# A change to a kernel

A Trainium2 kernel in raw Bass. Each change is traced through the code before it is run; then its result is given, and at the end why.

## The inputs

From the reference program:

~~~python
D_MODEL = 1024
BATCH = 1
SEQ = 512
DEPTH = 1
GRID_W = 64
D_CONV = 512
CONV_K = 31
NA_HEADS = 8
NA_HEAD_DIM = 64
D_NA = NA_HEADS * NA_HEAD_DIM
D_IN = 2 * D_CONV + 3 * D_NA
D_MIX = D_CONV + D_NA
WIN_H = 8
WIN_W = 16
QB = WIN_W
KBW = 2 * WIN_W
N_COL_BLOCKS = GRID_W // QB
N_EXPERTS = 32
TOP_K = 4
D_FF = D_MODEL
SWIGLU_LIMIT = 7.0
SWIGLU_ALPHA = 1.702
MOE_BLOCK = 128
EPS = 1e-5
kernel_name = "hybrid_conformer_conv_natten2d_moe_encoder"
_drawn_inputs = setup_inputs
def setup_inputs(seed: int = 0) -> dict:
    key = jax.random.key(seed)
    ks = jax.random.split(key, 22)
    def nrm(k, shape, scale):
        return jax.random.normal(k, shape, jnp.float32) * scale
    return {
        "x": nrm(ks[0], (BATCH, SEQ, D_MODEL), 1.0),
        "g_mix": 1.0 + nrm(ks[1], (DEPTH, D_MODEL), 0.02),
        "w_in": nrm(ks[2], (DEPTH, D_MODEL, D_IN), D_MODEL ** -0.5),
        "b_in": nrm(ks[3], (DEPTH, D_IN), 0.01),
        "conv_w": nrm(ks[4], (DEPTH, CONV_K, D_CONV), CONV_K ** -0.5),
        "conv_b": nrm(ks[5], (DEPTH, D_CONV), 0.01),
        "ln_g": 1.0 + nrm(ks[6], (DEPTH, D_CONV), 0.02),
        "ln_b": nrm(ks[7], (DEPTH, D_CONV), 0.01),
        "rpb": nrm(ks[8], (DEPTH, NA_HEADS, 2 * WIN_H - 1, 2 * WIN_W - 1), 0.02),
        "w_out": nrm(ks[9], (DEPTH, D_MIX, D_MODEL), D_MIX ** -0.5),
        "b_out": nrm(ks[10], (DEPTH, D_MODEL), 0.01),
        "g_ffn": 1.0 + nrm(ks[11], (DEPTH, D_MODEL), 0.02),
        "w_router": nrm(ks[12], (DEPTH, D_MODEL, N_EXPERTS), D_MODEL ** -0.5),
        "b_router": nrm(ks[13], (DEPTH, N_EXPERTS), 0.01),
        "w_gate": nrm(ks[14], (DEPTH, N_EXPERTS, D_MODEL, D_FF), D_MODEL ** -0.5),
        "b_gate": nrm(ks[15], (DEPTH, N_EXPERTS, D_FF), 0.01),
        "w_up": nrm(ks[16], (DEPTH, N_EXPERTS, D_MODEL, D_FF), D_MODEL ** -0.5),
        "b_up": nrm(ks[17], (DEPTH, N_EXPERTS, D_FF), 0.01),
        "w_down": nrm(ks[18], (DEPTH, N_EXPERTS, D_FF, D_MODEL), D_FF ** -0.5),
        "b_down": nrm(ks[19], (DEPTH, N_EXPERTS, D_MODEL), 0.01),
        "g_final": 1.0 + nrm(ks[20], (D_MODEL,), 0.02),
    }
def setup_inputs(seed=0):
    import zlib
    import numpy as np
    out = dict(_drawn_inputs(seed))
    spreads = {}
    factors = {'ln_b': 4.794,
     'rpb': 4.608,
     'b_gate': 8.0,
     'b_up': 8.0,
     'b_down': 8.0,
     'g_final': 8.702,
     'b_in': 2.667}
    for name, (base, spread) in spreads.items():
        noise = np.random.default_rng([zlib.crc32(name.encode()), seed]).standard_normal(out[name].shape)
        drawn = base * np.exp(spread * noise) if base else spread * noise
        out[name] = __import__('jax').numpy.asarray(drawn.astype(out[name].dtype))
    for name, factor in factors.items():
        out[name] = (out[name] * factor).astype(out[name].dtype)
    return out
~~~

## The kernel

This version passes the check below. Parts that the changes do not touch are left out, as marked.

~~~python
import numpy as np
import concourse.bass as bass
from concourse import mybir
from contextlib import ExitStack
F32 = mybir.dt.float32
F32R = mybir.dt.float32r
BF16 = mybir.dt.bfloat16
I32 = mybir.dt.int32
U32 = mybir.dt.uint32
ALU = mybir.AluOpType
ACT = mybir.ActivationFunctionType
AX = mybir.AxisListType
P = 128
SEQ, D_MODEL = 512, 1024
GRID_W, N_ROWS = 64, 8
QB = 16
NQ = GRID_W // QB
D_CONV, CONV_K = 512, 31
PAD = CONV_K // 2
HEADS, HEAD_DIM = 8, 64
WIN_H, WIN_W = 8, 16
N_EXPERTS, TOP_K, D_FF = 32, 4, 1024
EPS = 1e-5
SWIGLU_LIMIT, SWIGLU_ALPHA = 7.0, 1.702
NEG = 1e30
KD = D_MODEL // P
CC = D_CONV // P
HALF = D_MODEL // 2
RPB_H, RPB_W = 2 * WIN_H - 1, 2 * WIN_W - 1
RPB_PITCH = 64
RUN = WIN_H * RPB_PITCH
CAP = 112
EXTRA = (SEQ - 1) // CAP
MAX_OVERFLOW = (SEQ * TOP_K - 1) // CAP
N_BLOCKS = N_EXPERTS + MAX_OVERFLOW
COLS = N_BLOCKS + 2 - N_BLOCKS % 2
NJ = NQ * TOP_K
UNITS = 7
PIECES, PIECE = 12, 2048
HIGH_RING = 4
AHEAD = HIGH_RING - 1
POOL_PIECES = (11,)
DVE_PIECES = [i for i in range(PIECES) if i not in POOL_PIECES]
def encoder_kernel(nc, x, g_mix, w_in, b_in, conv_w, conv_b, ln_g, ln_b, rpb, w_out, b_out,
# ... lines 45 to 47 left out
    with ctx:
        def sb(name, shape, dt=F32):
            return ctx.enter_context(nc.sbuf_tensor(name, shape, dt))
        def sem(name):
            return ctx.enter_context(nc.semaphore(name))
        rpb_pad = nc.dram_tensor("rpb_pad", [QB, HEADS * RPB_H + 1, RPB_PITCH], F32, kind="Internal").ap()
        xn2_rows = nc.dram_tensor("xn2_rows", [SEQ, D_MODEL], F32, kind="Internal").ap()
        y_rows = nc.dram_tensor("y_rows", [N_BLOCKS * CAP, D_MODEL], F32, kind="Internal").ap()
        free = [-(-nc.sbuf_base // 64) * 64]
        def area(name, shape, dt=F32):
            at = free[0]
            align = 32
            size = int(np.prod(shape[1:])) * (2 if dt == BF16 else 4)
            free[0] = at + -(-size // align) * align
            return nc.alloc_sbuf_tensor_at(name, shape, dt, offset=at), at
        def sb(name, shape, dt=F32):
            return area(name, shape, dt)[0]
        def over(name, at, word, shape, dt=F32R):
            return nc.alloc_sbuf_tensor_at(name, shape, dt, offset=at + 4 * word)
# ... lines 67 to 78 left out
        w_low = [over(f"w_low{i}", *piece_at[i], [P, PIECE]) for i in range(PIECES)]
        bias_gu = over("bias_gu", a_at, 0, [P, D_MODEL])
        bias_d = over("bias_d", a_at, 1024, [P, D_MODEL])
        xT_high = over("xT_high", k_at, 0, [P, KD, CAP])
        xT_low = over("xT_low", k_at, 1024, [P, KD, CAP])
# ... lines 84 to 89 left out
        before = area_m[:, 1792:1920]
        def unit(s):
            return ring[:, s, :].rearrange("p (k f) -> p k f", k=KD)
# ... lines 93 to 102 left out
        sg = area_v[:, 0:1024].rearrange("p (b t) -> p b t", b=2)
        stage = area_m[:, 0:1024].rearrange("p (s q) -> p s q", s=8)
        raw_bias = area_m[:, 2048:3072].rearrange("p (b t) -> p b t", b=2)
        mask = area_m[:, 3072:3072 + 896]
# ... lines 107 to 122 left out
        y_sb = area_m[:, 1024:2048]
        bias_stage = area_v[:, 0:1024]
        down_stage = area_q[:, 1024:2048]
        g_lim = area_t[0:CAP, 0:1024].rearrange("p (b f) -> p b f", b=2)
        g_silu = area_t[0:CAP, 1024:2048].rearrange("p (b f) -> p b f", b=2)
# ... lines 128 to 144 left out
        first_slot, pos_i, slot = (over(name, t_at, 2048 + NJ * i, [P, NJ], I32)
                                   for i, name in enumerate(("first_slot", "pos_i", "slot")))
        ovf_exp = over("ovf_exp", t_at, 2048 + 3 * NJ, [1, MAX_OVERFLOW], I32)
        e_idx, rank, first_j, extra_j, is_extra, blk, pos, tmp_j = (area_q[:, NJ * i:NJ * (i + 1)] for i in range(8))
# ... lines 149 to 176 left out
        bank = [ctx.enter_context(nc.psum_tensor(f"bank{i}", [P, 512], F32)) for i in range(8)]
# ... lines 178 to 253 left out
        overflow_ready = sem("overflow_ready")
        xg_loaded = sem("xg_loaded")
        xg_transposed = sem("xg_transposed")
        high_ready = sem("high_ready")
# ... lines 258 to 261 left out
        bias_rows_loaded = sem("bias_rows_loaded")
        bias_high = sem("bias_high")
        bias_split = sem("bias_split")
        xT_high_ready = sem("xT_high_ready")
        xT_low_ready = sem("xT_low_ready")
        g_limited = sem("g_limited")
        g_sig_ready = sem("g_sig_ready")
        g_silu_ready = sem("g_silu_ready")
        u_limited = sem("u_limited")
        h_tok_ready = sem("h_tok_ready")
        h_transposed = sem("h_transposed")
        hT_high_ready = sem("hT_high_ready")
        hT_low_ready = sem("hT_low_ready")
        y_ready = sem("y_ready")
        y_stored = sem("y_stored")
        y_back = [sem(f"y_back{n}") for n in range(NQ)]
        combined = sem("combined")
        ss3_ready = sem("ss3_ready")
        final_ready = sem("final_ready")
        out_stored = sem("out_stored")
        def row_bcast(ap, n, offset=0):
            return bass.AP(ap.tensor, ap.offset + offset, [[0, P], [1, n]])
        def by_block(ap):
            return ap[0].rearrange("(r n c) d -> n r c d", r=N_ROWS, c=QB)
        x_blocks, out_blocks = by_block(x), by_block(out)
        win_v = w_in[0].rearrange("(k p) f -> p k f", p=P)
        wout_v = w_out[0].rearrange("(k p) f -> p k f", p=P)
        wg_v, wu_v, wd_v = (w[0].rearrange("e (k p) f -> e p k f", p=P) for w in (w_gate, w_up, w_down))
        def piece_src(i, e):
            if i < 8:
                mat, half, ks = (wg_v, wu_v)[i // 2 % 2], i // 4, i % 2
                return mat[e, :, 4 * ks:4 * ks + 4, half * HALF:(half + 1) * HALF]
            return wd_v[e, :, 2 * (i - 8):2 * (i - 8) + 2, :]
        def wait_low(eng, b, i):
            if i in POOL_PIECES:
                eng.wait_ge(low_last, len(POOL_PIECES) * b + POOL_PIECES.index(i) + 1)
            else:
                eng.wait_ge(low_ready, len(DVE_PIECES) * b + DVE_PIECES.index(i) + 1)
        def keys_of(n):
            return max(n - 1, 0), min(n + 2, NQ)
        def table_of(n, hd):
            if n == 0:
                return T_edge[:, hd, 0, :]
            if n == NQ - 1:
                return T_edge[:, hd, 1, :]
            return T_mid[:, hd, :]
        OUT_BANKS, T_BANKS = (2, 4), (0, 1, 3)
        PROJECT_AT = {10: (0, 0), 11: (1, 0), 13: (0, 1), 15: (1, 1)}
        RESIDUAL_AT = (14, 16)
        steps = [(n, hd) for n in range(NQ) for hd in range(HEADS)]
        NS = len(steps)
        block = ctx.enter_context(nc.Block())
        @block.sync
        def _(sp):
            for n in range(NQ):
                sp.dma_start(h[:, n, :], x_blocks[n]).then_inc(x_loaded[n], 16)
            sp.dma_start(stage[0:20, 0, :], b_in[0].rearrange("(c p) -> c p", p=P)).then_inc(stage_loaded, 16)
            sp.dma_start(stage[0:CONV_K * CC, 1, :],
                         conv_w[0].rearrange("k (c p) -> (k c) p", p=P)).then_inc(stage_loaded, 16)
            for i, col in enumerate((1, 0, 2, 3, 4)):
                sp.dma_start(unit(1 + i), win_v[:, :, col * HALF:(col + 1) * HALF]).then_inc(win_loaded[i], 16)
            sp.wait_ge(rpb_tile_loaded, 16)
            for c in range(QB):
                sp.dma_start(rpb_pad[c], rpb_tile[:, :]).then_inc(rpb_stored, 16)
            sp.wait_ge(rpb_stored, 16 * QB)
            copy_size = (HEADS * RPB_H + 1) * RPB_PITCH
            for pair in range(HEADS // 2):
                if pair:
                    sp.wait_ge(tables_ready, 6 * pair)
                for r in range(N_ROWS):
                    start = (2 * pair * RPB_H + WIN_H - 1 - r) * RPB_PITCH + QB - 1
                    src = bass.AP(rpb_pad.tensor, rpb_pad.offset + start,
                                  [[copy_size - 1, QB], [RPB_H * RPB_PITCH, 2], [1, RUN]])
                    sp.dma_start(raw_bias[r * QB:(r + 1) * QB, :, :], src).then_inc(raw_loaded, 16)
            spare = y_rows[N_EXPERTS * CAP:, :].rearrange("(p i) (j f) -> p (i j) f", p=CAP, f=D_MODEL)
            sp.wait_ge(zeros_ready, 1)
            sp.dma_start(spare, zeros[0:CAP].unsqueeze(1).to_broadcast([CAP, spare.shape[1], spare.shape[2]])).then_inc(y_stored, 16)
            sp.wait_ge(y_stored, 16)
            sp.dma_start(unit(6), wout_v[:, :, 0:HALF]).then_inc(wout_loaded, 16)
            sp.wait_ge(proj_done, 8)
            sp.dma_start(unit(1), wout_v[:, :, HALF:]).then_inc(wout_loaded, 16)
            def load(i, e):
                src = piece_src(i, e)
                sp.dma_start(w_raw[i][:, :].rearrange("p (k f) -> p k f", f=src.shape[2]), src).then_inc(raw_piece[i], 16)
            load(0, 0)
            load(1, 0)
            for g, i in ((12, 2), (16, 4), (20, 6)):
                sp.wait_ge(proj_done, g)
                load(i, 0)
                load(i + 1, 0)
            sp.wait_ge(wout_done, 2 * NQ)
            load(8, 0)
            load(9, 0)
            sp.wait_ge(overflow_ready, 2)
            load(10, 0)
            sp.wait_ge(xn2_stored, 16 * NQ)
            sp.wait_ge(xn2_transposed, 2 * NQ)
            load(11, 0)
            def weights(b, e):
                for i in range(PIECES):
                    sp.wait_ge(piece_used, PIECES * (b - 1) + i + 1)
                    load(i, e)
            with sp.Fori(1, N_EXPERTS) as b:
                weights(b, b)
            trips = sp.value_load(n_ovf[0:1, 0:1], min_val=0, max_val=MAX_OVERFLOW)
            with sp.If(trips > 0):
                with sp.Fori(N_EXPERTS, trips + N_EXPERTS) as b:
                    e = sp.value_load(ovf_exp[0:1, bass.ds(b - N_EXPERTS, 1)], min_val=0, max_val=N_EXPERTS - 1)
                    weights(b, e)
            for n in range(NQ):
                sp.wait_ge(final_ready, n + 1)
                sp.dma_start(out_blocks[n], y_tok[:, n * TOP_K, :]).then_inc(out_stored, 16)
            sp.wait_ge(out_stored, 16 * NQ)
        @block.gpsimd
        def _(pool):
            g = nc.gpsimd
            g.memset(minus_half[:, :], -0.5).then_inc(consts_ready, 1)
            g.memset(ident[:, :], 0.0).then_inc(consts_ready, 1)
            g.memset(ones_b[:, :], 1.0).then_inc(consts_ready, 1)
            g.memset(before, 1.0).then_inc(consts_ready, 1)
            g.memset(mean_w[:, :], 1.0 / D_CONV).then_inc(consts_ready, 1)
            g.memset(eps_col[:, :], EPS).then_inc(consts_ready, 1)
            pool.wait_ge(consts_ready, 6)
            g.affine_select(out=ident[:, :], in_=ident[:, :], compare_op=ALU.not_equal, fill=1.0,
                            base=0, pattern=[[-1, P]], channel_multiplier=1).then_inc(consts_ready, 1)
            g.affine_select(out=before, in_=before, compare_op=ALU.is_gt, fill=0.0,
                            base=0, pattern=[[1, P]], channel_multiplier=-1).then_inc(consts_ready, 1)
            g.memset(zeros, 0.0).then_inc(zeros_ready, 1)
            g.memset(rpb_tile[:, :], 0.0).then_inc(rpb_zeroed, 1)
            g.iota(iota_i[:, :], [[QB, 3], [0, N_ROWS], [1, QB]], base=0, channel_multiplier=0).then_inc(iotas_ready, 1)
            pool.wait_ge(consts_ready, 8)
            g.tensor_copy(before_b[:, :], before).then_inc(consts_ready, 1)
            g.iota(p_int[:, 0:1], [[0, 1]], base=0, channel_multiplier=1).then_inc(iotas_ready, 1)
            g.iota(iota_f[:, :], [[1, 128]], base=0, channel_multiplier=0,
                   allow_small_or_imprecise_dtypes=True).then_inc(iotas_ready, 1)
            g.iota(tok_id[:, :], [[P, NQ]], base=0, channel_multiplier=1,
                   allow_small_or_imprecise_dtypes=True).then_inc(iotas_ready, 1)
            g.iota(thresholds[:, :], [[CAP, EXTRA]], base=CAP, channel_multiplier=0,
                   allow_small_or_imprecise_dtypes=True).then_inc(iotas_ready, 1)
            g.memset(area_u[:, :], 0.0).then_inc(upad_zeroed, 1)
            pool.wait_ge(rpb_zeroed, 1)
            pool.dma_start(rpb_tile[0:HEADS * RPB_H, QB:QB + RPB_W],
                           rpb[0].rearrange("h a b -> (h a) b")).then_inc(rpb_tile_loaded, 16)
            def rstd_of(i, ready):
                g.tensor_scalar(ms[:, i:i + 1], ss[:, i:i + 1], 1.0 / D_MODEL, EPS, ALU.mult, ALU.add).then_inc(ms_ready, 1)
                pool.wait_ge(ms_ready, i + 1)
                g.tensor_tensor(rstd[:, i:i + 1], ms[:, i:i + 1], minus_half[:, :], ALU.pow).then_inc(rstd_ready, 1)
            for n in range(NQ):
                pool.wait_ge(ss_ready, n + 1)
                rstd_of(n, ss_ready)
            pool.wait_ge(bout_loaded, 16)
            for n in range(NQ):
                pool.wait_ge(xn_ready, n + 1)
                g.tensor_tensor(h[:, n, :], h[:, n, :], bout_row, ALU.add).then_inc(xb_ready, 1)
            pool.wait_ge(mask_step, 13)
            for hd in range(HEADS):
                pool.wait_ge(raw_loaded, 16 * N_ROWS * (hd // 2 + 1))
                raw = raw_bias[:, hd % 2, :].rearrange("p (r w) -> p r w", r=N_ROWS)
                for kind, (dst, m0, m1, o) in enumerate(((T_mid[:, hd, :], 0, 3, 0), (T_edge[:, hd, 0, :], 1, 3, 384),
                                                         (T_edge[:, hd, 1, :], 0, 2, 640))):
                    w = (m1 - m0) * P
                    src = raw[:, :, m0 * QB:m1 * QB].rearrange("p r (m c) -> p m r c", c=QB)
                    g.tensor_tensor(dst.rearrange("p (m r c) -> p m r c", r=N_ROWS, c=QB), src,
                                    mask[:, o:o + w].rearrange("p (m r c) -> p m r c", r=N_ROWS, c=QB),
                                    ALU.add).then_inc(tables_ready, 1)
            for c in range(CC):
                pool.wait_ge(ln_rs_ready, 1)
                g.tensor_tensor(mixedT[:, c, :], mixedT[:, c, :], ln_rs, ALU.mult).then_inc(ln_scaled, 1)
            for c in range(CC):
                pool.wait_ge(silu_sig_ready, c + 1)
                g.tensor_scalar(mixedT[:, c, :], mixedT[:, c, :], colT[:, 24 + c:25 + c], colT[:, 28 + c:29 + c],
                                ALU.mult, ALU.add).then_inc(ln_affine, 1)
                pool.wait_ge(ln_affine, c + 1)
                by_blocks = convT_out[c].rearrange("p (n r q) -> p n r q", n=NQ, q=QB)
                g.tensor_tensor(by_blocks, mixedT[:, c, :].rearrange("p (r n q) -> p n r q", n=NQ, q=QB),
                                by_blocks, ALU.mult).then_inc(silu_ready, 1)
            for n in range(NQ):
                pool.wait_ge(ss2_ready, n + 1)
                rstd_of(NQ + n, ss2_ready)
            def gather(b):
                g.tensor_copy(tok_now[:, :], tok_tab[:, bass.ds(b, 1)])
                pool.drain()
                g.indirect_dma_start(out=xg[0:CAP, :], out_offset=None, in_=xn2_rows,
                                     in_offset=bass.IndirectOffsetOnAxis(ap=tok_now[:, 0:1], axis=0)).then_inc(xg_loaded, 16)
            for i in range(AHEAD):
                pool.wait_ge(high_ready, i + 1)
                g.tensor_tensor(w_low[i][:, :], w_raw[i][:, :], w_high[:, i, :].bitcast(F32), ALU.subtract).then_inc(low_ready, 1)
            pool.wait_ge(bias_high, 2)
            pool.wait_ge(low_ready, AHEAD)
            for i, p in enumerate((32, 96)):
                g.tensor_tensor(bias_gu[p:p + 32, :], bias_stage[p:p + 32, :], bias_gu[p:p + 32, :].bitcast(F32),
                                ALU.subtract).then_inc(bias_split, 1)
                pool.wait_ge(bias_split, i + 1)
            g.tensor_tensor(bias_d[32:64, :], down_stage[32:64, :], bias_d[32:64, :].bitcast(F32), ALU.subtract).then_inc(bias_split, 1)
            pool.wait_ge(bias_split, 3)
            pool.wait_ge(table_ready, 1)
            pool.wait_ge(xn2_stored, 16 * NQ)
            pool.wait_ge(wout_done, 2 * NQ)
            gather(0)
            def select(e):
                g.tensor_copy(selector[:, :], is_expert[:, bass.ds(e, 1)].to_broadcast([P, CAP])).then_inc(selector_ready, 1)
            def low_part(b, i):
                pool.wait_ge(high_ready, PIECES * b + i + 1)
                g.tensor_tensor(w_low[i][:, :], w_raw[i][:, :],
                                w_high[:, i % HIGH_RING, :].bitcast(F32), ALU.subtract).then_inc(low_last, 1)
            def silu(b, half):
                pool.wait_ge(g_sig_ready, 2 * b + half + 1)
                g.tensor_tensor(g_silu[:, half], g_lim[:, half], g_silu[:, half], ALU.mult).then_inc(g_silu_ready, 1)
            def pool_block(b, next_e=None):
                pool.wait_ge(xg_loaded, 16 * (b + 1))
                pool.wait_ge(xg_transposed, b + 1)
                gather(b + 1)
                silu(b, 0)
                for i in POOL_PIECES:
                    if i < 7:
                        low_part(b, i)
                silu(b, 1)
                for i in POOL_PIECES:
                    if i >= 7:
                        low_part(b, i)
                if next_e is not None:
                    pool.wait_ge(piece_used, PIECES * b + 9)
                    select(next_e)
            select(0)
            pool_block(0, 1)
            with pool.Fori(1, N_EXPERTS - 1) as b:
                pool_block(b, b + 1)
            pool_block(N_EXPERTS - 1)
            pool.wait_ge(overflow_ready, 2)
            trips = pool.value_load(n_ovf[0:1, 0:1], min_val=0, max_val=MAX_OVERFLOW)
            with pool.If(trips > 0):
                with pool.Fori(N_EXPERTS, trips + N_EXPERTS) as b:
                    e = pool.value_load(ovf_exp[0:1, bass.ds(b - N_EXPERTS, 1)], min_val=0, max_val=N_EXPERTS - 1)
                    pool.wait_ge(piece_used, PIECES * b)
                    select(e)
                    pool_block(b)
            pool.wait_ge(slot_ready, 1)
            pool.wait_ge(y_stored, 16 * (trips + N_EXPERTS + 1))
            g.tensor_tensor(slot[:, :], first_slot[:, :], pos_i[:, :], ALU.add).then_inc(slot_ready, 1)
            pool.wait_ge(slot_ready, 2)
            for i in range(NJ):
                g.indirect_dma_start(out=y_tok[:, i, :], out_offset=None, in_=y_rows,
                                     in_offset=bass.IndirectOffsetOnAxis(ap=slot[:, i:i + 1], axis=0)).then_inc(y_back[i // TOP_K], 16)
            for n in range(NQ):
                pool.wait_ge(ss3_ready, n + 1)
                rstd_of(2 * NQ + n, ss3_ready)
        @block.scalar
        def _(act):
            s = nc.scalar
            act.dma_start(gmix_row, row_bcast(g_mix, D_MODEL)).then_inc(rows_loaded, 16)
            for i, vec in enumerate((conv_b, ln_g, ln_b)):
                act.dma_start(stage[20 + CC * i:20 + CC * (i + 1), 0, :],
                              vec[0].rearrange("(c p) -> c p", p=P)).then_inc(stage_loaded, 16)
            act.dma_start(bout_row, row_bcast(b_out, D_MODEL)).then_inc(bout_loaded, 16)
            def xnT_half(n):
                act.wait_ge(xn_transposed, 2 * n + 2)
                s.copy(xnT[:, 4:8, n * P:(n + 1) * P],
                       bank[4 + (2 * n + 1) % 4][:, :].rearrange("p (k t) -> p k t", k=4)).then_inc(xnT_act, 1)
            def pT_out(j):
                m0, m1 = keys_of(steps[j][0])
                w = (m1 - m0) * P
                act.wait_ge(p_transposed, j + 1)
                s.copy(PT_sb[:, 1, 0:w], bank[6][:, 0:w]).then_inc(pT_act, 1)
            for n in range(NQ):
                act.wait_ge(x_loaded[n], 16)
                if n:
                    act.wait_ge(ss_ready, n)
                s.activation(junk_norm[n % 2], h[:, n, :], ACT.Square, accum_out=ss[:, n:n + 1]).then_inc(ss_ready, 1)
            for n in range(NQ):
                xnT_half(n)
            act.wait_ge(cols_ready, 1)
            for c in range(CC):
                act.wait_ge(proj_done, 2 * c + 1)
                if c >= 2:
                    act.wait_ge(glu_ready, 4 * (c - 1))
                s.activation(sg[:, c % 2, :], bank[2 * c % 4][:, :], ACT.Sigmoid, bias=colT[:, 4 + c:5 + c]).then_inc(act_evac, 1)
            act.wait_ge(bq_ready, 1)
            for i in range(4):
                act.wait_ge(proj_done, 8 + i + 1)
                s.activation(qT[:, i, :], bank[i][:, :], ACT.Identity, bias=bq[:, i:i + 1], scale=HEAD_DIM ** -0.5).then_inc(act_evac, 1)
            act.wait_ge(xb_ready, NQ)
            for i in range(4):
                act.wait_ge(proj_done, 12 + i + 1)
                s.activation(kT[:, i, :], bank[i][:, :], ACT.Identity, bias=colT[:, 12 + i:13 + i]).then_inc(act_evac, 1)
            act.wait_ge(glu_ready, 16)
            for n in range(NQ):
                act.wait_ge(proj_done, 16 + n + 1)
# ... lines 549 to 580 left out
            def square2(n):
                act.wait_ge(h_ready, 2 * n + 2)
                if n:
                    act.wait_ge(ss2_ready, n)
                s.activation(junk, h[:, n, :], ACT.Square, accum_out=ss[:, NQ + n:NQ + n + 1]).then_inc(ss2_ready, 1)
            def xn2T_half(n):
                act.wait_ge(xn2_ready, n + 1)
                act.dma_start(xn2_rows[n * P:(n + 1) * P, :], xn2[:, n, :]).then_inc(xn2_stored, 16)
                act.wait_ge(xn2_transposed, 2 * n + 2)
                s.copy(xn2T[n // 2][:, n % 2, 4:8, :],
                       bank[T_BANKS[(2 * n + 1) % 3]][:, :].rearrange("p (k t) -> p k t", k=4)).then_inc(xn2T_act, 1)
# ... lines 592 to 599 left out
            def high_part(b, i, first=False):
                act.wait_ge(raw_piece[i], 16 * (b + 1))
                if not (first and i <= AHEAD):
                    act.wait_ge(piece_used, PIECES * b + i - AHEAD)
                s.copy(w_high[:, i % HIGH_RING, :], w_raw[i][:, :]).then_inc(high_ready, 1)
            act.wait_ge(xn2_transposed, 2 * NQ)
            act.wait_ge(xn2_stored, 16 * NQ)
            for i, mat in enumerate((b_gate, b_gate, b_up, b_up)):
                act.dma_start(bias_stage[32 * i:32 * i + 32, :], mat[0]).then_inc(bias_rows_loaded, 16)
            act.wait_ge(wout_done, 2 * NQ)
            for i in range(AHEAD):
# ... lines 611 to 618 left out
            for i in range(2):
                act.dma_start(down_stage[32 * i:32 * i + 32, :], b_down[0]).then_inc(bias_rows_loaded, 16)
            act.wait_ge(bias_rows_loaded, 96)
            s.copy(bias_gu[:, :], bias_stage).then_inc(bias_high, 1)
            s.copy(bias_d[0:64, :], down_stage[0:64, :]).then_inc(bias_high, 1)
            def rows_out(b):
                act.wait_ge(y_stored, 16 * (b + 1))
                act.wait_ge(piece_used, PIECES * (b + 1))
                for half in range(2):
                    s.copy(y_sb[0:CAP, half * HALF:(half + 1) * HALF], bank[4 + half][0:CAP, :]).then_inc(y_ready, 1)
                act.wait_ge(y_ready, 2 * b + 2)
                act.dma_start(y_rows[bass.ds(b * CAP, CAP), :], y_sb[0:CAP, :]).then_inc(y_stored, 16)
            def sigmoid(b, half):
                act.wait_ge(g_limited, 2 * b + half + 1)
                s.activation(g_silu[:, half], g_lim[:, half], ACT.Sigmoid, scale=SWIGLU_ALPHA).then_inc(g_sig_ready, 1)
            def four(ap, half):
                return ap[:, 4 * half:4 * half + 4, :]
            def out_of(i):
                return bank[i][:, 0:4 * CAP].rearrange("p (k t) -> p k t", k=4)
            def hT_high_part(b, half):
                act.wait_ge(h_transposed, 2 * b + half + 1)
                s.copy(four(hT_high, half), out_of(6 + half)).then_inc(hT_high_ready, 1)
            def xT_high_part(b, half):
                act.wait_ge(xg_transposed, b + 1)
                s.copy(four(xT_high, half), out_of(6 + half)).then_inc(xT_high_ready, 1)
# ... lines 644 to 679 left out
        def _(dve):
# ... lines 681 to 693 left out
            v.tensor_scalar(win_hi[:, :], win_lo[:, :], WIN_W - 1.0, None, ALU.add)
            for kind, (o, a, w) in enumerate(((0, 0, 384), (384, 128, 256), (640, 0, 256))):
                v.tensor_scalar(mask[:, o:o + w], iota_u[:, a:a + w], win_lo[:, kind:kind + 1], None, ALU.is_ge).then_inc(mask_step, 1)
            dve.wait_ge(mask_step, 9)
            for kind, (o, a, w) in enumerate(((0, 0, 384), (384, 128, 256), (640, 0, 256))):
                v.scalar_tensor_tensor(mask[:, o:o + w], iota_u[:, a:a + w], win_hi[:, kind:kind + 1],
                                       mask[:, o:o + w], ALU.is_le, ALU.mult).then_inc(mask_step, 1)
# ... lines 701 to 740 left out
            for c in range(CC):
                v.tensor_tensor(mixedT[:, c, :], mixedT[:, c, :], bank[4][:, :], ALU.subtract).then_inc(centred, 1)
            def scores(i):
                n, hd = steps[i]
                m0, m1 = keys_of(n)
                w = (m1 - m0) * P
                dve.wait_ge(qk_done, i + 1)
                if i >= 3:
                    dve.wait_ge(exp_ready, i - 2)
                v.tensor_tensor_reduce(out=S_sb[:, i % 3, 0:w], in0=bank[i % 2][:, 0:w], in1=table_of(n, hd),
                                       scale=1.0, scalar=-3.0e38, op0=ALU.add, op1=ALU.max,
                                       accum_out=row_max[:, i:i + 1]).then_inc(s_ready, 1)
                dve.wait_ge(s_ready, i + 1)
                v.tensor_scalar(neg_max[:, i:i + 1], row_max[:, i:i + 1], -1.0, None, ALU.mult).then_inc(neg_max_ready, 1)
            def residual(n, half):
                dve.wait_ge(wout_done, 2 * n + half + 1)
                v.tensor_tensor(h[:, n, half * HALF:(half + 1) * HALF], h[:, n, half * HALF:(half + 1) * HALF],
                                bank[OUT_BANKS[half]][:, :], ALU.add).then_inc(h_ready, 1)
            dve.wait_ge(tables_ready, 3 * HEADS)
            dve.wait_ge(xb_ready, NQ)
            for i in range(NS + 4):
                if i < NS:
                    scores(i)
                for half, at in enumerate(RESIDUAL_AT):
                    n = (i - at) // HEADS
                    if i >= at and (i - at) % HEADS == 0 and n < NQ - 1:
# ... lines 767 to 791 left out
            def norm2(n):
                dve.wait_ge(rstd_ready, NQ + n + 1)
                v.scalar_tensor_tensor(xn2[:, n, :], h[:, n, :], rstd[:, NQ + n:NQ + n + 1], gffn_row,
                                       ALU.mult, ALU.mult).then_inc(xn2_ready, 1)
                dve.wait_ge(xn2_transposed, 2 * n + 1)
                v.tensor_copy(xn2T[n // 2][:, n % 2, 0:4, :],
                              bank[T_BANKS[2 * n % 3]][:, :].rearrange("p (k t) -> p k t", k=4)).then_inc(xn2T_dve, 1)
            def top(n):
                dve.wait_ge(logits_done, n + 1)
                v.tensor_tensor(logits[:, n, :], bank[7][:, n * 32:(n + 1) * 32], br_row, ALU.add).then_inc(logits_ready, 1)
                dve.wait_ge(logits_ready, n + 1)
                v.max(top_val[:, n, :], logits[:, n, :]).then_inc(top_ready, 1)
                dve.wait_ge(top_ready, n + 1)
                v.max_index(top_idx[:, n, :], top_val[:, n, :], logits[:, n, :]).then_inc(route_step, 1)
            dve.wait_ge(norm_rows_loaded, 32)
            dve.wait_ge(router_loaded, 32)
            residual(NQ - 1, 0)
            norm2(0)
            residual(NQ - 1, 1)
            norm2(1)
            top(0)
            norm2(2)
            top(1)
            norm2(3)
            top(2)
            top(3)
            def low_part(b, i):
                if i in DVE_PIECES:
                    dve.wait_ge(high_ready, PIECES * b + i + 1)
                    v.tensor_tensor(w_low[i][:, :], w_raw[i][:, :],
                                    w_high[:, i % HIGH_RING, :].bitcast(F32), ALU.subtract).then_inc(low_ready, 1)
            n_steps = [NQ]
            def then(ins):
                n_steps[0] += 1
                ins.then_inc(route_step, 1)
                dve.wait_ge(route_step, n_steps[0])
            def wide(ap, n):
                return ap.unsqueeze(2).to_broadcast([ap.shape[0], ap.shape[1], n])
            def across(ap, n):
                return ap.unsqueeze(1).to_broadcast([ap.shape[0], n, ap.shape[1]])
            dve.wait_ge(route_step, NQ)
            dve.wait_ge(ss2_ready, NQ)
            then(v.tensor_copy(e_idx[:, :].rearrange("p (n j) -> p n j", j=TOP_K), top_idx[:, :, 0:TOP_K]))
            then(v.tensor_tensor(exp_1h, across(iota_f[:, 0:N_EXPERTS], NJ), wide(e_idx[:, :], N_EXPERTS), ALU.is_equal))
            with nc.allow_low_precision(reason="zeros and ones"):
                v.tensor_reduce(chosen[:, :, :], exp_1h.rearrange("p (n j) e -> p n e j", j=TOP_K), AX.X, ALU.add).then_inc(chosen_ready, 1)
            dve.wait_ge(rank_done, 1)
            then(v.tensor_copy(counts[:, :], bank[0][:, NQ * 32:NQ * 32 + 32]))
            then(v.tensor_tensor(picked.rearrange("p (n j) e -> p n j e", j=TOP_K),
                                 exp_1h.rearrange("p (n j) e -> p n j e", j=TOP_K),
                                 bank[0][:, 0:NQ * 32].rearrange("p (n e) -> p n e", n=NQ).unsqueeze(2).to_broadcast([P, NQ, TOP_K, N_EXPERTS]),
                                 ALU.mult))
            then(v.tensor_reduce(rank[:, :], picked, AX.X, ALU.add))
            over = cmp[:, 0:EXTRA * N_EXPERTS].rearrange("p (i e) -> p i e", i=EXTRA)
            then(v.tensor_tensor(over, across(counts[:, :], EXTRA), wide(thresholds[:, :], N_EXPERTS), ALU.is_gt))
            then(v.tensor_reduce(n_extra[:, :], over.rearrange("p i e -> p e i"), AX.X, ALU.add))
            v.memset(cum[:, :, 0:N_EXPERTS], 0.0)
            then(v.tensor_copy(cum[:, 0, N_EXPERTS:], n_extra[:, :]))
            cur, shift = 0, 1
            while shift < N_EXPERTS:
                then(v.tensor_tensor(cum[:, 1 - cur, N_EXPERTS:], cum[:, cur, N_EXPERTS:],
                                     cum[:, cur, N_EXPERTS - shift:2 * N_EXPERTS - shift], ALU.add))
                cur, shift = 1 - cur, 2 * shift
            upto = cum[:, cur, N_EXPERTS:]
            then(v.tensor_tensor(first_extra[:, :], upto, n_extra[:, :], ALU.subtract))
            then(v.tensor_tensor(picked, exp_1h, across(first_extra[:, :], NJ), ALU.mult))
            then(v.tensor_reduce(first_j[:, :], picked, AX.X, ALU.add))
            past = cmp[:, 0:NJ * EXTRA].rearrange("p (i t) -> p i t", i=NJ)
            then(v.tensor_tensor(past, wide(rank[:, :], EXTRA), across(thresholds[:, :], NJ), ALU.is_ge))
            then(v.tensor_reduce(extra_j[:, :], past, AX.X, ALU.add))
            then(v.scalar_tensor_tensor(pos[:, :], extra_j[:, :], -float(CAP), rank[:, :], ALU.mult, ALU.add))
            v.tensor_tensor(pos_1h[:, :, :], across(iota_f[:, 0:CAP], NJ), wide(pos[:, :], CAP), ALU.is_equal).then_inc(onehots_ready, 1)
            then(v.tensor_scalar(is_extra[:, :], extra_j[:, :], 1.0, None, ALU.min))
            then(v.tensor_tensor(tmp_j[:, :], first_j[:, :], extra_j[:, :], ALU.add))
            then(v.scalar_tensor_tensor(tmp_j[:, :], tmp_j[:, :], N_EXPERTS - 1.0, e_idx[:, :], ALU.add, ALU.subtract))
            then(v.tensor_tensor(tmp_j[:, :], tmp_j[:, :], is_extra[:, :], ALU.mult))
            then(v.tensor_tensor(blk[:, :], tmp_j[:, :], e_idx[:, :], ALU.add))
            then(v.tensor_tensor(blk_1h[:, :, :], across(iota_f[:, 0:COLS], NJ), wide(blk[:, :], COLS), ALU.is_equal))
            v.tensor_tensor(blk_1h[:, :, :].rearrange("p (n j) c -> p n (j c)", j=TOP_K),
                            blk_1h[:, :, :].bitcast(F32).rearrange("p (n j) c -> p n (j c)", j=TOP_K),
                            wide(tok_id[:, :], TOP_K * COLS), ALU.mult).then_inc(onehots_ready, 1)
            dve.wait_ge(table_done, 1)
            v.tensor_copy(tok_tab[:, :], bank[1][0:CAP, 0:COLS]).then_inc(table_ready, 1)
            v.tensor_scalar(first_slot[:, :], blk[:, :], float(CAP), None, ALU.mult)
            v.tensor_copy(pos_i[:, :], pos[:, :]).then_inc(slot_ready, 1)
            v.tensor_copy(n_ovf[:, :], cum[0:1, cur, 2 * N_EXPERTS - 1:]).then_inc(overflow_ready, 1)
            seen = cmp[0:1, :].rearrange("p (b e) -> p b e", e=N_EXPERTS)
            then(v.tensor_tensor(seen, wide(iota_f[0:1, 0:MAX_OVERFLOW], N_EXPERTS), across(cum[0:1, cur, N_EXPERTS:], MAX_OVERFLOW), ALU.is_ge))
            then(v.tensor_reduce(ovf_exp_f[:, :], seen, AX.X, ALU.add))
            v.tensor_scalar(ovf_exp[:, :], ovf_exp_f[:, :], N_EXPERTS - 1.0, None, ALU.min).then_inc(overflow_ready, 1)
            dve.wait_ge(gate_exp, 2 * NQ)
            then(v.reciprocal(gate_sum[:, :], gate_sum[:, :]))
            v.tensor_tensor(gates[:, :, :], gates[:, :, :], wide(gate_sum[:, :], TOP_K), ALU.mult).then_inc(gates_ready, 1)
            def four(ap, half):
                return ap[:, 4 * half:4 * half + 4, :]
            def out_of(i):
                return bank[i][:, 0:4 * CAP].rearrange("p (k t) -> p k t", k=4)
            def xT_low_part(b, half):
                dve.wait_ge(xT_high_ready, 2 * b + half + 1)
                v.tensor_tensor(four(xT_low, half), out_of(6 + half), four(xT_high, half).bitcast(F32), ALU.subtract).then_inc(xT_low_ready, 1)
            def hT_low_part(b, half):
                dve.wait_ge(hT_high_ready, 2 * b + half + 1)
                v.tensor_tensor(four(hT_low, half), out_of(6 + half), four(hT_high, half).bitcast(F32), ALU.subtract).then_inc(hT_low_ready, 1)
            def limit_gate(b, half):
                dve.wait_ge(piece_used, PIECES * b + 4 * half + 2)
                v.tensor_scalar(g_lim[:, half], bank[2 * half][0:CAP, :], SWIGLU_LIMIT, None, ALU.min).then_inc(g_limited, 1)
            def hidden(b, half):
                dve.wait_ge(piece_used, PIECES * b + 4 * half + 4)
                v.tensor_scalar(u_lim[:, half], bank[2 * half + 1][0:CAP, :], SWIGLU_LIMIT, -SWIGLU_LIMIT,
                                ALU.min, ALU.max).then_inc(u_limited, 1)
                dve.wait_ge(u_limited, 2 * b + half + 1)
                dve.wait_ge(g_silu_ready, 2 * b + half + 1)
                v.scalar_tensor_tensor(h_tok[:, half], u_lim[:, half], 1.0, g_silu[:, half], ALU.add, ALU.mult).then_inc(h_tok_ready, 1)
            def dve_block(b, has_next=True):
                for i in range(PIECES):
                    if i in (2, 6):
                        limit_gate(b, i // 4)
                    if i in (4, 8):
                        hidden(b, i // 4 - 1)
                    if i == 9:
                        hT_low_part(b, 1)
                    if i >= 10:
                        xT_low_part(b + 1, i - 10)
                    if i + AHEAD < PIECES:
                        low_part(b, i + AHEAD)
                    elif has_next:
                        low_part(b + 1, i + AHEAD - PIECES)
                    if i == 6:
                        hT_low_part(b, 0)
            for half in range(2):
                xT_low_part(0, half)
            dve.wait_ge(low_ready, AHEAD)
            dve_block(0)
            with dve.Fori(1, N_EXPERTS - 1) as b:
                dve_block(b)
            dve_block(N_EXPERTS - 1, has_next=False)
            trips = dve.value_load(n_ovf[0:1, 0:1], min_val=0, max_val=MAX_OVERFLOW)
            with dve.If(trips > 0):
                with dve.Fori(N_EXPERTS, trips + N_EXPERTS) as b:
                    for i in range(AHEAD):
                        low_part(b, i)
                    dve_block(b, has_next=False)
            dve.wait_ge(gates_ready, 1)
            for n in range(NQ + 1):
                if n < NQ:
                    dve.wait_ge(y_back[n], 16 * TOP_K)
                    for j in range(TOP_K):
                        if j:
                            dve.wait_ge(combined, TOP_K * n + j)
                        v.scalar_tensor_tensor(h[:, n, :], y_tok[:, n * TOP_K + j, :], gates[:, n, j:j + 1], h[:, n, :],
                                               ALU.mult, ALU.add).then_inc(combined, 1)
                if n:
                    m = n - 1
                    dve.wait_ge(rstd_ready, 2 * NQ + m + 1)
                    v.scalar_tensor_tensor(y_tok[:, m * TOP_K, :], h[:, m, :], rstd[:, 2 * NQ + m:2 * NQ + m + 1], gfin_row,
                                           ALU.mult, ALU.mult).then_inc(final_ready, 1)
        @block.tensor
        def _(pe):
            t = nc.tensor
            pe.wait_ge(consts_ready, 9)
            for n in range(NQ):
                pe.wait_ge(xn_ready, n + 1)
                for half in range(2):
                    i = 2 * n + half
                    if i >= 4:
                        pe.wait_ge(xnT_act if half else xnT_dve, n - 1)
                    for c in range(4):
                        k = 4 * half + c
                        last = t.transpose(bank[4 + i % 4][:, c * P:(c + 1) * P], xn_tile[:, n % 2, k * P:(k + 1) * P], ident[:, :])
                    last.then_inc(xn_transposed, 1)
                if n == 0:
                    pe.wait_ge(stage_loaded, 16 * 5)
                    t.transpose(bank[0][:, 0:32], stage[0:32, 0, :], ident[0:32, 0:32])
                    rows = CONV_K * CC
                    last = t.transpose(bank[0][:, 32:32 + rows], stage[0:rows, 1, :], ident[0:rows, 0:rows])
                    last.then_inc(stage_transposed, 1)
            pe.wait_ge(xnT_dve, NQ)
            pe.wait_ge(xnT_act, NQ)
            pe.wait_ge(cols_ready, 1)
            groups = [(1 + i % 2, i // 2) for i in range(8)] + [(3, c) for c in range(4)] + [(4, c) for c in range(4)]
            for g, (s, c) in enumerate(groups):
                pe.wait_ge(win_loaded[s - 1], 16)
                if 4 <= g < 12 and g % 2:
# ... lines 975 to 994 left out
            def qk(i):
                n, hd = steps[i]
                m0, m1 = keys_of(n)
                p0 = (hd % 2) * HEAD_DIM
                if i >= 2:
                    pe.wait_ge(s_ready, i - 1)
                t.matmul(bank[i % 2][:, 0:(m1 - m0) * P], qT[p0:p0 + HEAD_DIM, hd // 2, n * P:(n + 1) * P],
                         kT[p0:p0 + HEAD_DIM, hd // 2, m0 * P:m1 * P], start=True, stop=True).then_inc(qk_done, 1)
            def transpose_p(i):
                m0, m1 = keys_of(steps[i][0])
                pe.wait_ge(exp_ready, i + 1)
                if i >= 2:
                    pe.wait_ge(pT_act if i % 2 else pT_dve, i // 2)
                for m in range(m1 - m0):
                    last = t.transpose(bank[6 if i % 2 else 3][:, m * P:(m + 1) * P], P_sb[:, i % 3, m * P:(m + 1) * P], ident[:, :])
                last.then_inc(p_transposed, 1)
            def pv(i):
                n, hd = steps[i]
                m0, m1 = keys_of(n)
                pe.wait_ge(pT_act if i % 2 else pT_dve, i // 2 + 1)
                if hd == 0 and n >= 1:
                    pe.wait_ge(o_ready, n)
                for m in range(m0, m1):
                    last = t.matmul(bank[7][:, hd * HEAD_DIM:(hd + 1) * HEAD_DIM],
                                    PT_sb[:, i % 2, (m - m0) * P:(m - m0 + 1) * P],
                                    v_sb[:, m, hd * HEAD_DIM:(hd + 1) * HEAD_DIM], start=(m == m0), stop=(m == m1 - 1))
                last.then_inc(pv_done, 1)
            def transpose_o(n):
                pe.wait_ge(o_ready, n + 1)
                if n:
                    pe.wait_ge(oT_ready, n)
                for c in range(4):
                    last = t.transpose(bank[5][:, c * P:(c + 1) * P], O_sb[:, c * P:(c + 1) * P], ident[:, :])
                last.then_inc(o_transposed, 1)
# ... lines 1029 to 1095 left out
            def transpose_x(b):
                pe.wait_ge(xg_loaded, 16 * (b + 1))
                for k in range(KD):
                    last = t.transpose(bank[6 + k // 4][:, (k % 4) * CAP:(k % 4 + 1) * CAP], xg[0:CAP, k * P:(k + 1) * P],
                                       ident[0:CAP, 0:CAP])
                last.then_inc(xg_transposed, 1)
            def transpose_h(b, half):
                pe.wait_ge(h_tok_ready, 2 * b + half + 1)
                for c in range(4):
                    last = t.transpose(bank[6 + half][:, c * CAP:(c + 1) * CAP], h_tok[:, half, c * P:(c + 1) * P],
                                       ident[0:CAP, 0:CAP])
                last.then_inc(h_transposed, 1)
            def three(to, high, low, i, at, k, stop):
                hi, lo = w_high[:, i % HIGH_RING, at:at + HALF], w_low[i][:, at:at + HALF]
                t.matmul(to, high[:, k, :], hi, start=False, stop=False)
                t.matmul(to, high[:, k, :], lo, start=False, stop=False)
                return t.matmul(to, low[:, k, :], hi, start=False, stop=stop)
            def pe_block(b):
                pe.wait_ge(xT_low_ready, 2 * (b + 1))
                pe.wait_ge(selector_ready, b + 1)
                for i in range(PIECES):
                    if i < 8:
                        to = bank[i // 2][0:CAP, :]
                        if i % 2 == 0:
                            rows, cols = 64 * (i // 2 % 2), HALF * (i // 4)
                            t.matmul(to, selector[rows:rows + 64, :], bias_gu[rows:rows + 64, cols:cols + HALF],
                                     start=True, stop=False)
                        wait_low(pe, b, i)
                        for k in range(4):
                            last = three(to, xT_high, xT_low, i, k * HALF, 4 * (i % 2) + k, i % 2 == 1 and k == 3)
                    else:
                        if i == 8:
                            for half in range(2):
                                t.matmul(bank[4 + half][0:CAP, :], selector[0:64, :], bias_d[0:64, half * HALF:(half + 1) * HALF],
                                         start=True, stop=False)
                        wait_low(pe, b, i)
# ... lines 1132 to 1145 left out
            transpose_x(0)
            pe.wait_ge(bias_split, 3)
            pe_block(0)
            with pe.Fori(1, N_EXPERTS) as b:
# ... lines 1150 to 1155 left out
_INS = ['x', 'g_mix', 'w_in', 'b_in', 'conv_w', 'conv_b', 'ln_g', 'ln_b', 'rpb', 'w_out', 'b_out', 'g_ffn',
        'w_router', 'b_router', 'w_gate', 'b_gate', 'w_up', 'b_up', 'w_down', 'b_down', 'g_final']
def kernel(**inputs):
# ... lines 1159 to 1164 left out
    for name in _INS:
        a = _np.ascontiguousarray(inputs[name])
        arrays[f"in_{name}"] = a
        args.append(nc.dram_tensor(f"in_{name}", a.shape, _mybir.dt.from_np(a.dtype), kind="ExternalInput").ap())
    args.append(nc.dram_tensor("out_0", (1, SEQ, D_MODEL), F32, kind="ExternalOutput").ap())
# ... lines 1170 to 1173 left out
~~~

## The check

Each version is built for the chip and then run in the instruction-level simulator with its race detector on. The run must end, and the outputs must be finite and agree with the reference within bounds. A version can fail by a data race, a semaphore race, a deadlock, NaN or inf, wrong values, a read of memory that it has not written, or a refusal by the build. The simulator fills memory that was never written with NaN and refuses most reads of bytes that still belong to an earlier tile.

## Change 1, to the kernel above

~~~diff
--- before.py
+++ after.py
@@ -353,6 +353,7 @@
             load(8, 0)
             load(9, 0)
             sp.wait_ge(overflow_ready, 2)
+            sp.wait_ge(xg_loaded, 16)
             load(10, 0)
             sp.wait_ge(xn2_stored, 16 * NQ)
             sp.wait_ge(xn2_transposed, 2 * NQ)
@@ -448,16 +449,17 @@
                 g.tensor_tensor(w_low[i][:, :], w_raw[i][:, :], w_high[:, i, :].bitcast(F32), ALU.subtract).then_inc(low_ready, 1)
             pool.wait_ge(bias_high, 2)
             pool.wait_ge(low_ready, AHEAD)
-            for i, p in enumerate((32, 96)):
-                g.tensor_tensor(bias_gu[p:p + 32, :], bias_stage[p:p + 32, :], bias_gu[p:p + 32, :].bitcast(F32),
+            def bias_low(low, stage, p, i):
+                g.tensor_tensor(low[p:p + 32, :], stage[p:p + 32, :], low[p:p + 32, :].bitcast(F32),
                                 ALU.subtract).then_inc(bias_split, 1)
-                pool.wait_ge(bias_split, i + 1)
-            g.tensor_tensor(bias_d[32:64, :], down_stage[32:64, :], bias_d[32:64, :].bitcast(F32), ALU.subtract).then_inc(bias_split, 1)
-            pool.wait_ge(bias_split, 3)
+                pool.wait_ge(bias_split, i)
+            bias_low(bias_gu, bias_stage, 32, 1)
             pool.wait_ge(table_ready, 1)
             pool.wait_ge(xn2_stored, 16 * NQ)
             pool.wait_ge(wout_done, 2 * NQ)
             gather(0)
+            bias_low(bias_gu, bias_stage, 96, 2)
+            bias_low(bias_d, down_stage, 32, 3)
             def select(e):
                 g.tensor_copy(selector[:, :], is_expert[:, bass.ds(e, 1)].to_broadcast([P, CAP])).then_inc(selector_ready, 1)
             def low_part(b, i):
~~~

### Trace

1. Hunk by hunk. SP gains `sp.wait_ge(xg_loaded, 16)` between `sp.wait_ge(overflow_ready, 2)` and `load(10, 0)`. Pool turns the bias subtractions into `bias_low(low, stage, p, i)`. The first, on `bias_gu[32:64]`, stays before `gather(0)`. The second (`bias_gu[96:128]`) and third (`bias_d[32:64]`) move after it. Buffers: `bias_gu`, `bias_d`, `bias_stage` (area_v 0:1024), `down_stage` (area_q 1024:2048). Semaphores: `bias_split`, `xg_loaded`.

2. Operands of `bias_low`. The calls give rows 32:64 of `bias_gu`, 96:128 of `bias_gu`, and 32:64 of `bias_d`. These are the old slices exactly, SBUF only, with the same `bitcast(F32)`. The parameter `stage` shadows the outer tensor only inside the function. The counts 1, 2, 3 match the three increments of `bias_split`, each awaited on Pool before the next instruction. `pe.wait_ge(bias_split, 3)` still asks for the final value.

3. Are the late subtractions' inputs written? `pool.wait_ge(bias_high, 2)` stands ahead of all three. ACT raises it by the copies into `bias_gu` and `bias_d`, after `act.wait_ge(bias_rows_loaded, 96)`: four gate/up rows and two down rows, 6 × 16 = 96. Every staging DMA has landed.

4. Can SP's new wait close a cycle? `gather(0)` raises `xg_loaded` to 16. Before it Pool needs `low_ready` 3, `bias_high` 2, `table_ready` 1, `xn2_stored` 64 and `wout_done` 8. The three low pieces need `raw_piece[0..2]`, and SP issues `load(0,0)` to `load(2,0)` earlier. `table_ready` comes from DVE before its second `overflow_ready`, which SP already awaits. ACT's visible waits before `bias_high` need neither piece 10 nor 11; lines 611 to 618 are left out. The old code's pieces 10 and 11 feed only later work in the visible lines. No cycle appears.

5. Can `xg_loaded` >= 16 be met by different increments? `gather(1)` sits in `pool_block(0, 1)` after `pool.wait_ge(xg_loaded, 16)`. The first gather has thus finished before the second is issued, so the first 16 come from `gather(0)` alone. The Trainium skill's DMA page says only the full 16 means all data landed, which this wait asks for.

6. What lost its order? Formerly the gather's completion implied `bias_split` 3; now it implies only 1. Work released by `xg_loaded` 16 may overlap subtractions two and three. List: PE `transpose_x(0)` into banks 6 and 7; ACT `xT_high_part(0, …)` at k_at 0 and `high_part(0, 3)` into `w_high`; DVE `xT_low_part(0, …)` at k_at 1024; DVE `low_part(0, 3)` into `w_low`; SP `load(10)` and `load(11)`; and the gather's own write of `xg`.

7. Do these touch the bias bytes? xT lies in the k area, while the biases lie at a_at and the stages in v and q. GpSimd reads no PSUM here. For the loads: before the change, loads 10 and 11 waited for no `bias_split`, so a piece under a stage would already have raced with the subtraction. `w_low` uses `piece_at[i]`; twelve raw plus twelve low pieces of 8 KiB and a 32 KiB high ring make 224 KiB, above the 208 usable, so low parts must share storage, probably with their raw pieces. `piece_at` is left out, as is the definition of `xg`; neither is guessed.

8. Does PE use an unfinished bias? `transpose_x(0)` uses `xg`, then `pe.wait_ge(bias_split, 3)` precedes `pe_block(0)`, where the first `selector` × `bias_gu` matmul occurs. Everything fed by `piece_used`, including `limit_gate`, `hidden` and the hT copies, lies behind that wait. DVE's `limit_gate(0, 0)`, when i == 2, needs `piece_used` 2.

9. Pool neighbours. `select(0)` follows `bias_low(…, 3)` and its wait, so `selector` is written after the subtractions. The gather's `tok_now` copy and `pool.drain()` are intact, and `bias_low` does not write `tok_now`. `gather(1)` overwrites `xg` only after `xg_transposed` 1.

10. Later trips: `xg_loaded` is 32 for block 1 and onward as before; SP's new wait runs once, outside the loops. `load(11, 0)` merely starts later; its users wait on `raw_piece[11]`.

11. Weighing: no visible fault. The riskiest access is the late read of `bias_stage` and `down_stage` beside the gather's write; the visible consumers are closed by `pe.wait_ge(bias_split, 3)`. A residual doubt is the unseen placement of `xg`. The forecast is a pass.

Verdict before the run: it passes the check (chance of passing: 80 in 100).

### Result

The version failed with a data race.

~~~text
RaceCondition: Serialization hazard (Pool instruction with Q7 core 6 reading SBUF partitions 96-111 then Pool instruction with Q7 core 0 reading SBUF partitions 96-111): the earlier instruction completes at semaphore $195 >= 16 and engine Pool has only waited for $195 >= 0 when the current instruction issues; two Q7 cores both reading, or both writing, the same 16 SBUF partitions at the same time can corrupt data and hang the Pool engine (seen on trn2 hardware). Make the Pool engine wait for the earlier instruction's completion before it issues the current one.
Earlier instruction:
I-561 :  PL DMACopy out=[dt.float32@area_m_56_set:[[4096, 112], [1, 1024]]] in=[dt.float32@xn2_rows_set:[[1024, 512], [1, 1024]], dt.int32@tok_now_121_set:[[1, 112], [1, 1]], R[Pool_last_index_559]] queue=qPoolDynamic mode=Copy oob_is_err=True cce_op=AluOpType.bypass single_packet=False ant_dge_precooked=False  update:S[xg_loaded]+=16
Current instruction:
I-562 :  PL TensorTensor out=[dt.float32r@bias_gu_83_set+98304:[[1024, 32], [1, 1024]]] in=[dt.float32@area_v_54_set+196608:[[2048, 32], [1, 1024]], dt.float32@bias_gu_83_set+98304:[[1024, 32], [1, 1024]]] op=AluOpType.subtract  update:S[bias_split]++1
~~~

## Trying a fix

The earlier instruction, I-561, is `gather(0)`: it reads 112 indices from `tok_now`, so its Q7 core 6 reads partitions 96-111. The current one, I-562, is `bias_low(bias_gu, bias_stage, 96, 2)`. Its cores are counted from start partition 96, so its core 0 reads the same 96-111. The gather completes at `xg_loaded` 16, for which Pool has waited only to 0; `pool.drain()` stands before the gather. Moving the subtraction below `gather(0)` set this off. The third call, starting at partition 32, has the same slip: its core 0 meets the gather's core 2 on 32-47. A repair that keeps both calls behind the gather on Pool must make Pool wait for the gather's completion before both. One wait ahead of the second call serves, and keeps the gather ahead of them; swapping the calls would still leave a mismatched start partition.

~~~diff
--- before.py
+++ after.py
@@ -459,4 +459,5 @@
             pool.wait_ge(wout_done, 2 * NQ)
             gather(0)
+            pool.wait_ge(xg_loaded, 16)
             bias_low(bias_gu, bias_stage, 96, 2)
             bias_low(bias_d, down_stage, 32, 3)
~~~

The wait asks for the full 16, which only `gather(0)` can supply, since `gather(1)` is issued later on Pool. It closes both pairs. The gather needs nothing from the late subtractions, so no cycle arises. The message puts its output in `area_m`, apart from both staging areas. PE still waits for `bias_split` 3. The remaining risk is an unseen overlap between the stages and work that `xg_loaded` now releases early; it looks small. Chance of passing: 88 in 100.

The patched version passed the check.

The run confirms that the wait removes the reported hazard and shows no second fault; the patched version was not run on a chip. The patch cures the fault: a Pool instruction that puts other cores than the gather's on the same 16 partitions, both reading or both writing, needs the gather complete. It gives up the overlap of the gather with the two late subtractions, but keeps the gather ahead of them and SP's new wait. That the same wait was also needed for the third subtraction was not tested alone.

## Why change 1 failed

The rule comes from the message and from how a Pool instruction is spread: cores are counted from an operand's start partition, so unrelated buffers can still put two cores on the same 16 partitions.

Before the change, `pool.wait_ge(bias_split, 3)` closed the subtractions ahead of the gather. After it came `select(0)`, whose operands start at partition 0 as the gather's do.

The hazard is real on trn2: the message names corruption and a hung Pool engine, so a chip is exposed too.

The trace in hindsight. Step 9 fell short. It rightly says "The gather's `tok_now` copy and `pool.drain()` are intact, and `bias_low` does not write `tok_now`", but tested the new neighbours for shared bytes only. It never worked out which core serves which partitions.

The code printed the evidence. `gather` ends in an indirect DMA with only `.then_inc(xg_loaded, 16)`, and the next instruction starts at another partition. Around these subtractions the original closed each change of start partition with a wait: `pool.wait_ge(low_ready, AHEAD)` before the first, `pool.wait_ge(bias_split, i + 1)` after each of the two on `bias_gu`, and `pool.wait_ge(bias_split, 3)` before the gather.

Step 6 saw that the gather's completion no longer implied all three subtractions, but listed only what that completion releases and the gather's own write of `xg`. It missed what runs on Pool while the gather is still reading its indices. Step 11's "no visible fault" is false: both Pool instructions are printed. It named the late reads "beside the gather's write" as the riskiest access, but answered with `pe.wait_ge(bias_split, 3)`, a wait on PE that cannot order two Pool instructions. The patched version puts the missing wait on Pool itself. The counts in steps 3 and 5 hold.

To carry over. When a Pool instruction moves behind another whose completion Pool has not awaited, map the operands' partitions to cores, for elementwise instructions from each operand's own start partition, and count an indirect DMA's index reads too. If different cores both read, or both write, the same 16 partitions, Pool must wait for the earlier instruction's completion even when no bytes are shared.
